# A change to a kernel

A Trainium2 kernel in raw Bass. Each change is traced through the code before it is run; then its result is given, and at the end why.

## The inputs

From the reference program:

~~~python
D_MODEL = 2048
BATCH = 1
SEQ = 256
DEPTH = 1
HEAD_DIM = 64
SCALE = HEAD_DIM ** -0.5
Q_BLOCK = 128
NORM_EPS = 1e-6
NEG = -1e30
TINY = 1e-30
DIL_GROUPS = ((128, 1), (512, 4), (2048, 16))
N_DIL_GROUPS = 3
A_HEADS = 8
A_WIDTH = A_HEADS * HEAD_DIM
B_HEADS = 16
B_KV_GROUPS = 2
B_HEADS_PER_GROUP = B_HEADS // B_KV_GROUPS
CMP_LEN = 32
CMP_STRIDE = 16
CMP_HIDDEN = 256
SEL_LEN = 64
SEL_TOPK = 16
SEL_LOCAL = 2
FORCED_SCORE = 1e6
WIN = 512
B_WIDTH = B_HEADS * HEAD_DIM
C_HEADS = 8
C_VDIM = 2 * HEAD_DIM
C_WIDTH = C_HEADS * C_VDIM
N_BUCKETS = 32
BIAS_MAX_DIST = 2048
N_BIAS_A = N_DIL_GROUPS * A_HEADS
N_BIAS_HEADS = N_BIAS_A + B_HEADS + C_HEADS
D_FF = 4 * D_MODEL
N_BRANCHES = 3
IN_SPLITS = (
    3 * N_DIL_GROUPS * A_HEADS * HEAD_DIM,
    B_HEADS * HEAD_DIM,
    6 * B_KV_GROUPS * HEAD_DIM,
    3 * B_HEADS,
    C_HEADS * 2 * HEAD_DIM,
    C_HEADS * 2 * HEAD_DIM,
    C_HEADS * C_VDIM,
    N_BRANCHES * D_MODEL,
)
IN_COLS = sum(IN_SPLITS)
def setup_inputs(seed: int = 0) -> dict:
    key = jax.random.key(seed)
    ks = jax.random.split(key, 24)
    f32 = jnp.float32
    L = DEPTH
    def w(k, shape, fan_in):
        return jax.random.normal(k, shape, f32) * fan_in ** -0.5
    def gain(k, shape):
        return 1.0 + 0.02 * jax.random.normal(k, shape, f32)
    return {
        "x": jax.random.normal(ks[0], (BATCH, SEQ, D_MODEL), f32),
        "rel_bias": 0.2 * jax.random.normal(ks[1], (N_BUCKETS, N_BIAS_HEADS), f32),
        "w_in": w(ks[2], (L, D_MODEL, IN_COLS), D_MODEL),
        "cmp_k_pos": 0.2 * jax.random.normal(ks[3], (L, CMP_LEN, HEAD_DIM), f32),
        "cmp_v_pos": 0.2 * jax.random.normal(ks[4], (L, CMP_LEN, HEAD_DIM), f32),
        "cmp_k_w1": w(ks[5], (L, CMP_LEN * HEAD_DIM, CMP_HIDDEN), CMP_LEN * HEAD_DIM),
        "cmp_k_w2": w(ks[6], (L, CMP_HIDDEN, HEAD_DIM), CMP_HIDDEN),
        "cmp_v_w1": w(ks[7], (L, CMP_LEN * HEAD_DIM, CMP_HIDDEN), CMP_LEN * HEAD_DIM),
        "cmp_v_w2": w(ks[8], (L, CMP_HIDDEN, HEAD_DIM), CMP_HIDDEN),
        "diff_lambda": 0.1 * jax.random.normal(ks[9], (L, 4, HEAD_DIM), f32),
        "diff_norm": gain(ks[10], (L, C_VDIM)),
        "w_branch_a": w(ks[11], (L, A_WIDTH, D_MODEL), A_WIDTH),
        "w_branch_b": w(ks[12], (L, B_WIDTH, D_MODEL), B_WIDTH),
        "w_branch_c": w(ks[13], (L, C_WIDTH, D_MODEL), C_WIDTH),
        "w_out": w(ks[14], (L, D_MODEL, D_MODEL), D_MODEL),
        "norm_mix_pre": gain(ks[15], (L, D_MODEL)),
        "norm_mix_post": gain(ks[16], (L, D_MODEL)),
        "norm_mlp_pre": gain(ks[17], (L, D_MODEL)),
        "norm_mlp_post": gain(ks[18], (L, D_MODEL)),
        "w_up": w(ks[19], (L, D_MODEL, D_FF), D_MODEL),
        "w_down": w(ks[20], (L, D_FF, D_MODEL), D_FF),
    }
def setup_inputs(seed=0):
    import zlib
    import numpy as np
    out = dict(_drawn_inputs(seed))
    spreads = {}
    factors = {'cmp_k_pos': 78.403,
     'diff_lambda': 3.712,
     'diff_norm': 3.6,
     'norm_mix_post': 10.626,
     'norm_mlp_pre': 36.152,
     'norm_mlp_post': 60.346,
     'cmp_v_pos': 2.842}
    for name, (base, spread) in spreads.items():
        noise = np.random.default_rng([zlib.crc32(name.encode()), seed]).standard_normal(out[name].shape)
        drawn = base * np.exp(spread * noise) if base else spread * noise
        out[name] = jnp.asarray(drawn.astype(out[name].dtype))
    for name, factor in factors.items():
        out[name] = (out[name] * factor).astype(out[name].dtype)
    return out
~~~

## The kernel

This version passes the check below. Parts that the changes do not touch are left out, as marked.

~~~python
import math
from contextlib import ExitStack
import concourse.bass as bass
from concourse import mybir
from concourse.alu_op_type import AluOpType as ALU
F32 = mybir.dt.float32
F32R = mybir.dt.float32r
ACT = mybir.ActivationFunctionType
AX = mybir.AxisListType.X
P = 128
D = 2048
SEQ = 256
HD = 64
DFF = 8192
KC = D // P
# ... lines 16 to 24 left out
NCMP = 15
# ... lines 26 to 31 left out
CH = KC // UR
# ... lines 33 to 82 left out
def trunk(nc, x, rel_bias, w_in, cmp_k_pos, cmp_v_pos, cmp_k_w1, cmp_k_w2, cmp_v_w1, cmp_v_w2, diff_lambda,
          diff_norm, w_branch_a, w_branch_b, w_branch_c, w_out, norm_mix_pre, norm_mix_post, norm_mlp_pre,
          norm_mlp_post, w_up, w_down, identity, bucket_onehot, distance_mask, block_mask, out):
    bias_table = nc.dram_tensor("bias_table", (48, 512), F32, kind="Internal").ap()
    gate_dram = nc.dram_tensor("gate_dram", (P, 12, 1024), F32, kind="Internal").ap()
    hankel = bass.AP(bias_table.tensor, 0, [[512, 48], [1, P], [1, 256]])
    ctx = ExitStack()
    sems = {}
    def sem(name):
        if name not in sems:
            sems[name] = ctx.enter_context(nc.semaphore(name))
        return sems[name]
    base = 16512
    regions = {"small": [0, 5888], "ring": [5888, 49152], "h": [55040, 32768], "u": [87808, 65536],
               "f": [153344, 59392]}
    marks = {k: v[0] for k, v in regions.items()}
    def put(region, name, shape, dt=F32, at=None):
        size = 4 * math.prod(shape[1:])
        off = marks[region] if at is None else regions[region][0] + at
        off = (off + 31) // 32 * 32
        assert off + size <= regions[region][0] + regions[region][1], (name, off + size)
        if at is None:
            marks[region] = off + size
        return nc.alloc_sbuf_tensor_at(name, shape, dt, offset=base + off)
    ident = put("small", "ident", [P, P])
    columns = put("small", "columns", [P, 64])
    ssq_parts = put("small", "ssq_parts", [P, 4, 2, 4])
    rstd_q = put("small", "rstd_q", [P, 2])
    rstd_neg = put("small", "rstd_neg", [P, 2])
    ssq = put("small", "ssq", [P, 4, 2])
    mean = put("small", "mean", [P, 4, 2])
    root = put("small", "root", [P, 4, 2])
    inv = put("small", "inv", [P, 4, 2])
    newton = put("small", "newton", [P, 4, 2])
    rstd = put("small", "rstd", [P, 4, 2])
    head_gates = put("small", "head_gates", [P, 2, 3, 16])
    negmax = put("small", "negmax", [P, 2, 8])
    sums = put("small", "sums", [P, 2, 8])
    coef = put("small", "coef", [P, 2, 4])
    rsum = put("small", "rsum", [P, 2, 4])
    a_negmax = put("small", "a_negmax", [P, 2, 24])
    a_sums = put("small", "a_sums", [P, 2, 24])
    a_min = put("small", "a_min", [P, 2, 8])
    a_w = put("small", "a_w", [P, 2, 24])
    a_ws = put("small", "a_ws", [P, 2, 24])
    a_tot = put("small", "a_tot", [P, 2, 8])
    lam2 = put("small", "lam2", [P, 4])
    neg_lam = put("small", "neg_lam", [P, 1])
    c_ssq = put("small", "c_ssq", [P, 2, 8])
    c_mean = put("small", "c_mean", [P, 2, 8])
    c_root = put("small", "c_root", [P, 2, 8])
    c_rstd = put("small", "c_rstd", [P, 2, 8])
    sub_gain = put("small", "sub_gain", [P, P])
    bmask = put("small", "bmask", [P, 2, NCMP])
    m_max = put("small", "m_max", [P, 2, 16])
    m_sum = put("small", "m_sum", [P, 2, 16])
    m_coef = put("small", "m_coef", [P, 2, 16])
    kc_diag = put("small", "kc_diag", [P, 2, 2, NCMP])
    raw = put("ring", "raw", [P, RING, UR, W])
    w_hi = put("ring", "w_hi", [P, RING, UR, W], F32R)
    w_lo = put("ring", "w_lo", [P, RING, UR, W], F32R)
    h_hi = put("h", "h_hi", [P, KC, SEQ], F32R)
    h_lo = put("h", "h_lo", [P, KC, SEQ], F32R)
    q_c = put("u", "q_c", [P, 8, SEQ])
    k_c = put("u", "k_c", [P, 8, SEQ])
# ... lines 148 to 154 stand in the diff
    cmp_t = put("u", "cmp_t", [P, 4, SEQ])
# ... lines 156 to 162 stand in the diff
    o_hi = put("u", "o_hi", [P, 20, SEQ], F32R, at=0)
    o_lo = put("u", "o_lo", [P, 20, SEQ], F32R, at=20480)
    u_hi = put("u", "u_hi", [P, 32, SEQ], F32R, at=0)
    u_lo = put("u", "u_lo", [P, 32, SEQ], F32R, at=32768)
    o_a = put("f", "o_a", [P, 3, 2, 512])
    k_a = put("f", "k_a", [P, 12, SEQ])
    q_a = put("f", "q_a", [P, 12, SEQ])
    stage = put("f", "stage", [P, 2, 2, W])
    q_pad = put("f", "q_pad", [P, 4, SEQ])
    bias = put("f", "bias", [P, 4, SEQ])
    p_t = put("f", "p_t", [P, 2, 384])
    w2k = put("f", "w2k", [P, 2, 2, HD])
    w2v = put("f", "w2v", [P, 2, HD])
    o_c = put("f", "o_c", [P, 2, 1024], at=12288)
    o_b = put("f", "o_b", [P, 2, 1024], at=24576)
    merged = put("f", "merged", [P, 2, 2, 128], at=36864 + 4096)
    dup = put("f", "dup", [P, 2, 8, 2, HD], at=0)
    rows64 = put("f", "rows64", [64, P], at=0)
    onehot = put("f", "onehot", [32, 512], at=1024)
    dmask = put("f", "dmask", [48, 512], at=3072)
    rel = put("f", "rel", [32, 48], at=5120)
    table = put("f", "table", [48, 512], at=6144)
    lam_rows = put("f", "lam_rows", [P, 4, HD], at=8192)
    lam_prod = put("f", "lam_prod", [P, 2, HD], at=9216)
    cmp_l = put("f", "cmp_l", [P, 2, 16, NCMP], at=36864 + 8192 + 4096)
    cmp_p = put("f", "cmp_p", [P, 2, 16, 32], at=36864 + 8192)
    cmp_pt = put("f", "cmp_pt", [P, 8, P], at=36864 + 4096)
    vc_diag = put("f", "vc_diag", [P, 2, 4, HD], at=36864 + 16384)
    c_square = put("f", "c_square", [P, 8, P], at=20480)
    gates_in = put("f", "gates_in", [P, 2, 3, 2, W], at=0)
    br_tmp = put("f", "br_tmp", [P, 2, W], at=24576)
    br_stage = put("f", "br_stage", [P, 2, 2, W], at=45056)
    mid = put("f", "mid", [P, 2, D], at=0)
    y = put("f", "y", [P, 2, D], at=16384)
    gain_row = put("f", "gain_row", [P, D], at=32768)
    squares = put("f", "squares", [P, W], at=53248)
    up_stage = put("f", "up_stage", [P, 2, 2, W], at=40960)
    ps = ctx.enter_context(nc.psum_tensor("ps", [P, 8, 512], F32))
    T_BANK = 6
    w_in_v = w_in.rearrange("l (c p) n -> p (l c) n", p=P)
    w_out_v = w_out.rearrange("l (c p) n -> p (l c) n", p=P)
    w_up_v = w_up.rearrange("l (c p) n -> p (l c) n", p=P)
    w_down_v = w_down.rearrange("l (c p) n -> p (l c) n", p=P)
    w_br_v = [w.rearrange("l (c p) n -> p (l c) n", p=P) for w in (w_branch_a, w_branch_b, w_branch_c)]
    BR_UNITS = [2, 4, 4]
    BR_KC = [0, 4, 12]
    def attn(kind, i, j):
        if kind == "a":
            return i * 4 + j // 2, i * 4 + j // 2, i * 8 + j
        if kind == "b":
            key = i // 2 + 2 * ((j // 2) % 2)
            return i * 2 + j // 4, key, i * 4 + (24 + 2 * (j // 4) + j % 2)
        return i * 4 + j // 2, i * 4 + j // 2, i * 4 + (40 + j // 2)
    FIRST_IT = {"a": 0, "c": 3, "b": 5}
    LOOPS = [("a", 3), ("c", 2), ("b", 4)]
    def bank_of(kind, j):
        n = j // 2 if kind == "c" else j // 4
        return n, 6 + n % 2
    def banks_before(kind):
        return {"a": 0, "c": 6, "b": 14}[kind], 4 if kind == "c" else 2
    def bank_last(kind):
        return [1, 3, 5, 7] if kind == "c" else [3, 7]
    block = ctx.enter_context(nc.Block())
    @block.sync
    def _(sp):
# ... lines 228 to 240 left out
        sp.dma_start(ident[:, :], identity).then_inc(sem("ident_loaded"), 16)
# ... lines 242 to 259 left out
        with sp.Fori(0, 2) as i:
            chunk(Pos(U0["v_c"], CH, i), w_in_v, 0, CH, i * W + C_V)
        def store_gates(c):
            sp.wait_ge(sem("gates_made"), c + 1)
            sp.dma_start(gate_dram[:, bass.ds(c, 1), :].rearrange("p a n -> p (a n)"),
                         stage[:, 0, :, :].rearrange("p t n -> p (t n)")).then_inc(sem("gates_stored"), 16)
        for c in range(2):
            chunk(Pos(U0["gate"] + CH * c), w_in_v, 0, CH, M_G + W * c)
        with sp.Fori(2, 12) as i:
            chunk(Pos(U0["gate"], CH, i), w_in_v, 0, STORE_AT, i * W + M_G)
            store_gates(i - 2)
            chunk(Pos(U0["gate"] + STORE_AT, CH, i), w_in_v, UR * STORE_AT, CH - STORE_AT, i * W + M_G, s0=STORE_AT)
        def load_gates(n, b):
            sp.wait_ge(sem("gates_stored"), 16 * (4 * b + n + 1))
            wait(sp, sem("merge_done"), n - 1)
            sp.dma_start(gates_in[:, n % 2, b, :, :].rearrange("p t n -> p (t n)"), gate_dram[:, 4 * b + n, :]
                         ).then_inc(sem(f"gates_loaded{n % 2}_{b}"), 16)
        for n in range(4):
            gates_at = {4: [(0, 2)] if n else [], 6: [] if n else [(0, 2)], 7: [(1, 0)], 9: [(1, 1)]}
            for b in range(3):
                for j in range(BR_UNITS[b]):
                    before = sum(BR_UNITS[:b]) + j
                    chunk(Pos(U0["branch"] + 10 * n + before), w_br_v[b], UR * j, 1, W * n, s0=(10 * n + before) % RING)
                    if n == 0 and before == 2:
                        store_gates(10)
                    if n == 0 and before == 3:
                        sp.wait_ge(sem("o_split_lo"), 10)
                        load_gates(0, 0)
                    if n == 0 and before == 5:
                        load_gates(0, 1)
                    if n == 1 and before == 1:
                        store_gates(11)
                    for ahead, branch in gates_at.get(before, ()):
                        if n + ahead < 4:
                            load_gates(n + ahead, branch)
        with sp.Fori(0, 4) as i:
            chunk(Pos(U0["out"], CH, i), w_out_v, 0, CH, i * W)
        def up(h, i):
            for c in range(2):
                chunk(Pos(U0[f"up{h}"] + CH * c, 2 * CH, i), w_up_v, 0, CH, i * (2 * W) + (h * DFF // 2 + W * c))
        def down(h, i):
            chunk(Pos(U0[f"down{h}"], 16, i), w_down_v, 32 * h, 16, i * W)
        for h in range(2):
            with sp.Fori(0, 4) as i:
                up(h, i)
            with sp.Fori(0, 4) as i:
                down(h, i)
        for b in range(4):
            sp.wait_ge(sem("result_ready"), 2 * b + 2)
            sp.dma_start(out[0].rearrange("(t p) n -> p t n", p=P)[:, :, W * b:W * b + W],
                         mid[:, :, W * b:W * b + W]).then_inc(sem("stored"), 16)
        sp.wait_ge(sem("stored"), 64)
    @block.gpsimd
    def _(pool):
        pool_count = pool.alloc_register("pool_count")
        def load(dst, src, name="const_loaded"):
            pool.dma_start(dst, src).then_inc(sem(name), 16)
        load(onehot[:, :], bucket_onehot)
        load(dmask[:, :], distance_mask)
        load(rel[:, :], rel_bias)
        load(bmask[:, :, :], block_mask)
        load(lam_rows[:, :, :], bass.AP(diff_lambda.tensor, 0, [[0, P], [HD, 4], [1, HD]]))
        load(sub_gain[:, :], bass.AP(diff_norm.tensor, 0, [[0, P], [1, P]]))
# ... lines 323 to 328 stand in the diff
            for j in range(8):
                tile, _, row = attn(kind, i, j)
                half = slice(64 * (j % 2), 64 * (j % 2) + 64)
                behind = held(pool, pool_count, (m0 + j).count(-3))
                pool.wait_ge(sem("pad_zero"), 1)
                wait(pool, sem("scores_ready"), behind)
                pool.tensor_copy(q_pad[half, j % 4, :], src[half, bass.ds(tile, 1), :].rearrange("p a n -> p (a n)")
                                 ).then_inc(sem("query_ready"), 1)
                pool.wait_ge(sem("table_stored"), 16)
                wait(pool, sem("logits_ready"), behind)
                pool.dma_start(bias[:, j % 4, :], hankel[bass.ds(row, 1)].rearrange("a p n -> (a p) n")).then_inc(
                    sem(f"bias_loaded{j % 4}"), 16)
        def cmp_weights(i):
            for dst, src in ((w1k, cmp_k_w1), (w1v, cmp_v_w1)):
                pool.dma_start(dst[:, bass.ds(i * 4, 4), :], src.rearrange("l (c p) n -> p (l c) n", p=P)[
                    :, bass.ds(i * 4, 4), :]).then_inc(sem("w1_loaded"), 16)
        for name, n in (("tevac_v", T0["gate"]), ("tevac_s", T0["gate"])):
            pool.wait_ge(sem(name), n)
        for kind, n in LOOPS:
            queries_and_bias(kind, 0)
            if kind == "b":
                pool.wait_ge(sem("pv_done"), 8 * FIRST_IT["b"])
                cmp_weights(0)
            with pool.Fori(1, n) as i:
                queries_and_bias(kind, i)
                if kind == "b":
                    cmp_weights(i)
        pool.wait_ge(sem("pv_done"), 72)
        w2_k = cmp_k_w2.rearrange("l (c p) n -> p (l c) n", p=P)
        for a in range(2):
            pool.dma_start(w2k[:, :, a, :], w2_k).then_inc(sem("w2_loaded"), 16)
        pool.dma_start(w2v[:, :, :], cmp_v_w2.rearrange("l (c p) n -> p (l c) n", p=P)).then_inc(sem("w2_loaded"), 16)
        pool.memset(kc_diag[:, :, :, :], 0.0).then_inc(sem("cmp_zero"), 1)
        pool.memset(hid_v[:, :, :, :, :], 0.0).then_inc(sem("cmp_zero"), 1)
        pool.memset(vc_diag[:, :, :, :], 0.0).then_inc(sem("cmp_zero"), 1)
        pool.memset(cmp_p[:, :, :, :], 0.0).then_inc(sem("cmp_zero"), 1)
        pool.wait_ge(sem("gates_stored"), 16 * 12)
        pool.dma_start(gain_row[:, :], bass.AP(norm_mix_post.tensor, 0, [[0, P], [1, D]])).then_inc(sem("gain_loaded"), 16)
        pool.wait_ge(sem("merge_done"), 4)
        for t in range(2):
            pool.dma_start(mid[:, t, :], x[0, t * P:(t + 1) * P, :]).then_inc(sem("x_again"), 16)
        pool.wait_ge(sem("evac_v"), V0["up0"])
        pool.dma_start(gain_row[:, :], bass.AP(norm_mlp_post.tensor, 0, [[0, P], [1, D]])).then_inc(sem("gain_loaded"), 16)
    @block.tensor
    def _(pe):
        def unit(u, slot, hi, lo, kc, pair, cols=W, first=False, last=False, free=None):
            pe.wait_ge(sem("lo_ready"), u.count(1))
            for t in range(2):
                if free is not None:
                    for name, value in free[t]:
                        wait(pe, sem(name), value)
                acc = ps[:, 2 * pair + t, 0:cols]
                for k in range(UR):
                    tok = slice(t * P, (t + 1) * P)
                    a, b = first and k == 0, last and k == UR - 1
                    pe.matmul(acc, hi[:, kc + k, tok], w_hi[:, slot, k, 0:cols], start=a, stop=False)
                    pe.matmul(acc, hi[:, kc + k, tok], w_lo[:, slot, k, 0:cols], start=False, stop=False)
                    mm = pe.matmul(acc, lo[:, kc + k, tok], w_hi[:, slot, k, 0:cols], start=False, stop=b)
                if last and t == 0:
                    mm.then_inc(sem("half_done"), 1)
            mm.then_inc(sem("unit_used"), 1)
        def chunk(u, n, hi, lo, kc, pair, cols=W, s0=0, between=(), free=None, before_last=None):
            for j in range(n):
# ... lines 392 to 398 left out
        def transposed(t, source, ready):
# ... lines 400 to 403 left out
            for q in range(4):
                for h in range(2):
                    tr = pe.transpose(ps[:, T_BANK + q // 2, 256 * (q % 2) + P * h:256 * (q % 2) + P * h + P],
                                      source(q, h), ident[:, :])
            tr.then_inc(sem("transposed"), 1)
        def first_chunk(k, u, src, ready, free, also=None):
            def pair(g):
                ready(g)
                wait(pe, sem(f"h_lo{k}"), 2 * (g - 3))
                for c in range(2):
                    for t in range(2):
                        kc = 2 * g + c
                        tr = pe.transpose(ps[:, 2 + g % 4, 256 * c + P * t:256 * c + P * t + P],
                                          src[:, t, kc * P:(kc + 1) * P], ident[:, :])
                tr.then_inc(sem(f"h_t{k}"), 1)
# ... lines 419 to 430 left out
        def columns_transpose():
            pe.wait_ge(sem("columns_loaded"), 16 * 4)
            pe.transpose(ps[:, 7, 0:64], rows64[:, :], ident[0:64, 0:64]).then_inc(sem("columns_t"), 1)
# ... lines 434 to 476 left out
        def maps(kind, i):
            it = FIRST_IT[kind]
            m0 = Pos(8 * it, 8, i)
            keys = {"a": k_a, "b": k_b, "c": k_c}[kind]
            ob0, ob_n = banks_before(kind)
            def scores(j):
                _, tile, _ = attn(kind, i, j)
                wait(pe, sem("query_ready"), (m0 + j).count(1))
                wait(pe, sem("logits_ready"), (m0 + j).count(-1))
                key = keys[:, bass.ds(tile, 1), :].rearrange("p a n -> p (a n)")
                pe.matmul(ps[:, 2 + j % 2, 0:P], q_pad[:, j % 4, 0:P], key[:, 0:P], start=True, stop=True)
                pe.matmul(ps[:, 2 + j % 2, P:3 * P], q_pad[:, j % 4, P:2 * P], key, start=True,
                          stop=True).then_inc(sem("scores_ready"), 1)
            def transposes(j):
                half = Pos(4 * it, 4, i) + j // 2
                wait(pe, sem("probs_ready"), (m0 + j).count(1))
                wait(pe, sem(f"pt_copied{j % 2}"), half.count())
                for b in range(3):
                    tr = pe.transpose(ps[:, 4 + j % 2, b * P:(b + 1) * P], logits[:, j % 4, b * P:(b + 1) * P],
                                      ident[:, :])
                tr.then_inc(sem("pt_ready"), 1)
            def outputs(j):
                half = Pos(4 * it, 4, i) + j // 2
                n, bank = bank_of(kind, j)
                wait(pe, sem(f"pt_copied{j % 2}"), half.count(1))
                if j == 0 or bank_of(kind, j - 1)[0] != n:
                    wait(pe, sem("o_taken"), (Pos(ob0, ob_n, i) + n).count(-1))
                if kind == "a":
                    at = j % 4
                    val = [v_a[:, s, bass.ds(i * 512 + 64 * j, 64)] for s in range(2)]
                elif kind == "b":
                    at = j % 4
                    val = [v_b[:, s, (j // 2) % 2, bass.ds((i // 2) * 64, 64)] for s in range(2)]
                else:
                    at = j % 2
                    val = [v_c[:, s, bass.ds(i * 512 + 128 * (j // 2), 128)] for s in range(2)]
                n_out = 128 if kind == "c" else 64
                o = [ps[:, bank, 256 * t + n_out * at:256 * t + n_out * at + n_out] for t in range(2)]
                pe.matmul(o[0], p_t[:, j % 2, 0:P], val[0], start=True, stop=True)
                pe.matmul(o[1], p_t[:, j % 2, P:2 * P], val[0], start=True, stop=False)
                pe.matmul(o[1], p_t[:, j % 2, 2 * P:3 * P], val[1], start=False, stop=True).then_inc(
                    sem("pv_done"), 1)
            u = Pos(U0["gate"] + CH * it, CH, i)
            for s in range(-1, CH):
                if s >= 0:
                    unit(u + s, s % RING, h_hi, h_lo, UR * s, 0, W, s == 0, s == CH - 1,
                         gates_free(Pos(it, 1, i)) if s == 0 else None)
                for j in range(8):
                    if SCORES_AT[j] + 1 == s:
                        transposes(j)
                for j in range(8):
                    if SCORES_AT[j] + 2 == s:
                        outputs(j)
                for j in range(8):
                    if SCORES_AT[j] == s:
                        scores(j)
        def gates_free(c):
            first = isinstance(c.count(), int) and c.count() == 0
            e = Pos(S0["gate"] + 2 * c.k, 2 * c.per, c.i)
            return [[("evac_v", V0["gate"])] if first else [("evac_s", e.count(-1))], [("evac_s", e.count())]]
        for kind, n in LOOPS:
            maps(kind, 0)
            with pe.Fori(1, n) as i:
                maps(kind, i)
        def compress_first(v):
# ... lines 542 to 558 stand in the diff
            pe.wait_ge(sem("gelu_ready"), 3)
            for hc in range(2):
                pe.matmul(ps[:, 3, 0:30], w2k[:, hc, :, :].rearrange("p a n -> p (a n)"), hid_k[:, hc, :],
                          start=hc == 0, stop=hc == 1)
            for g in range(2):
                for hc in range(2):
                    mm = pe.matmul(ps[:, 3, 64 + 64 * g:128 + 64 * g],
                                   hid_v[:, hc, g, :, :].rearrange("p a n -> p (a n)"), w2v[:, hc, :],
                                   start=hc == 0, stop=hc == 1)
            mm.then_inc(sem("compressed_mm"), 1)
        def cmp_scores():
            pe.wait_ge(sem("compressed"), 1)
            pe.wait_ge(sem("o_split_lo"), 6)
            for t in range(2):
                for h in range(8):
                    mm = pe.matmul(ps[:, 4 + t, 2 * NCMP * h:2 * NCMP * (h + 1)], q_b[:, h, t * P:(t + 1) * P],
                                   kc_diag[:, h // 4, :, :].rearrange("p a n -> p (a n)"), start=True, stop=True)
            mm.then_inc(sem("cmp_scores"), 1)
        def cmp_transposes():
            pe.wait_ge(sem("cmp_probs"), 1)
            for n in range(8):
                t, q = n // 4, n % 4
                tr = pe.transpose(ps[:, 6 + n // 4, P * (n % 4):P * (n % 4) + P],
                                  cmp_p[:, t, 4 * q:4 * q + 4, :].rearrange("p a n -> p (a n)"), ident[:, :])
            tr.then_inc(sem("cmp_pt"), 1)
        def cmp_outputs():
            pe.wait_ge(sem("cmp_pt_copied"), 1)
            for n in range(8):
                t, q = n // 4, n % 4
                mm = pe.matmul(ps[:, 2 + 2 * t + q // 2, 256 * (q % 2):256 * (q % 2) + 256], cmp_pt[:, n, :],
                               vc_diag[:, q // 2, :, :].rearrange("p a n -> p (a n)"), start=True, stop=True)
            mm.then_inc(sem("cmp_pv"), 1)
        def output_transposes(q):
            g, bank = O_PAIRS[q], O_BANKS[q]
            pe.wait_ge(sem("a_summed" if g < 2 else "b_ready" if g < 6 else "c_ready"), 2 if g < 2 else 1)
            if bank in (6, 7):
                pe.wait_ge(sem("o_taken"), 22)
            before = [k for k in range(q) if O_BANKS[k] == bank]
            wait(pe, sem("o_split_lo"), before[-1] + 1 if before else 0)
            for c in range(2):
                b = 2 * g + c
                for t in range(2):
                    src = (o_a[:, 0, t, P * b:P * b + P] if b < 4 else
                           o_b[:, t, P * (b - 4):P * (b - 3)] if b < 12 else o_c[:, t, P * (b - 12):P * (b - 11)])
                    tr = pe.transpose(ps[:, bank, 256 * c + P * t:256 * c + P * t + P], src, ident[:, :])
            tr.then_inc(sem("o_transposed"), 1)
        pe_steps = {0: [lambda: compress_first(0)], 1: [lambda: compress_first(1)], 3: [hidden_transposes], 5: [compress2], 7: [cmp_scores], 11: [cmp_transposes],
                    13: [cmp_outputs]}
        for q, n in enumerate(O_AT):
            pe_steps.setdefault(n, []).append(lambda q=q: output_transposes(q))
        for n in range(NSTEP):
            c, s = divmod(n, CH)
            unit(Pos(U0["gate"] + 72 + n), s % RING, h_hi, h_lo, UR * s, 0, W, s == 0, s == CH - 1,
                 gates_free(Pos(9 + c)) if s == 0 else None)
            for f in pe_steps.get(n, ()):
                f()
        pe.wait_ge(sem("o_split_lo"), 10)
        pe.wait_ge(sem("evac_s"), S0["branch"])
        for n in range(4):
            for b in range(3):
                before = sum(BR_UNITS[:b])
                t = Pos(T0["branch"] + n - 1)
                between = [] if (n == 0 or b != 1) else [
                    lambda t=t, n=n: transposed(t, lambda q, h: br_stage[:, (n - 1) % 2, h, q * P:(q + 1) * P],
# ... lines 623 to 667 left out
    def _(act):
# ... lines 669 to 700 left out
        def first_chunk(k, u, src, ready):
# ... lines 702 to 715 left out
            for j in range(CH):
# ... lines 717 to 722 left out
                square(k, t, slice(b, b + 1), src[:, t, W * b:W * b + W]).then_inc(sem(f"squared{k}"), 1)
# ... lines 724 to 730 left out
        act.activation(root[:, 1, :], ident[:, 0:2], ACT.Sqrt).then_inc(sem("root_table"), 1)
# ... lines 732 to 743 left out
        def values(name, i, dst, after=None):
# ... lines 745 to 761 left out
        chunk(u2, CH, after=tiles(t + 1, q_b, 4))
# ... lines 763 to 913 left out
    def _(dve):
# ... lines 915 to 950 left out
        def rstd_first(k, name, value):
            dve.wait_ge(sem(name), value)
            chain(f"rstd_steps{k}", [
                lambda: dve.tensor_reduce(ssq[:, k, :], ssq_parts[:, k, :, :], AX, ALU.add),
                lambda: dve.tensor_scalar(mean[:, k, :], ssq[:, k, :], 1.0 / D, EPS, ALU.mult, ALU.add)])
        def rstd_second(k):
            dve.wait_ge(sem(f"root{k}"), 1)
            a, b, c, n = inv[:, k, :], newton[:, k, :], rstd[:, k, :], mean[:, k, :]
            chain(f"rstd_steps{k}", [
# ... lines 960 to 962 left out
                lambda: dve.tensor_scalar(b, b, -0.5, 1.5, ALU.mult, ALU.add),
# ... lines 964 to 990 left out
        def make_table():
            dve.wait_ge(sem("table_mm"), 1)
            dve.tensor_tensor(table[:, :], ps[0:48, 6, :], dmask[:, :], ALU.add).then_inc(sem("table_ready"), 1)
# ... lines 994 to 996 left out
        for n in range(2):
            dve.tensor_tensor_reduce(lam_prod[:, n, :], lam_rows[:, 2 * n, :], lam_rows[:, 2 * n + 1, :], 1.0, 0.0,
                                     ALU.mult, ALU.add, lam2[:, n:n + 1]).then_inc(sem("lam_steps"), 1)
# ... lines 1000 to 1011 left out
        def values(name, i, dst, after=None):
# ... lines 1013 to 1016 left out
        dve.scalar_tensor_tensor(neg_lam[:, :], lam2[:, 3:4], -LAM_INIT, lam2[:, 2:3], ALU.add, ALU.subtract).then_inc(
# ... lines 1018 to 1039 left out
        chunk(u2, CH, after=tiles(t + 1, q_b, 4))
# ... lines 1041 to 1054 left out
        chain("bgate_steps", [
            lambda: dve.tensor_scalar(head_gates[:, :, :, :], head_gates[:, :, :, :], 1.0, None, ALU.add),
# ... lines 1057 to 1061 left out
        def gate_plus(c):
            dve.wait_ge(sem("evac_s"), Pos(S0["gate"] + 2, 2, c).count())
            dve.tensor_scalar(stage[:, 0, :, :], stage[:, 0, :, :], 1.0, None, ALU.add).then_inc(sem("gate_plus1"), 1)
# ... lines 1065 to 1076 left out
        def blocks():
            for v in range(2):
                for g in range(2):
                    for par in range(2):
                        half = slice(64 * par, 64 * par + 64)
                        t = cmp_t[half, 2 * v + g, :]
                        src = bass.AP(t.tensor, t.offset + par, [list(t.ap[0]), [2, KC], [CSTRIDE, NCMP]])
                        pos = columns[half, 32 + 16 * v:48 + 16 * v].rearrange("p (c a) -> p c a", a=1)
                        dve.tensor_tensor(blocks_t[half, v, :, NCMP * g:NCMP * g + NCMP], src,
                                          pos.to_broadcast([64, KC, NCMP]), ALU.add).then_inc(sem("blocks_ready"), 1)
# ... lines 1087 to 1089 left out
        def maps(kind, i, extra=None):
# ... lines 1091 to 1094 left out
            def add_bias(j):
# ... lines 1096 to 1101 left out
                dve.tensor_tensor_reduce(logits[:, j % 4, 0:P], ps[:, 2 + j % 2, 0:P], bias[:, j % 4, P - 1::-1], -1.0,
                                         3.0e38, ALU.add, ALU.min, negmax[:, 0, j:j + 1])
                dve.tensor_tensor_reduce(logits[:, j % 4, P:3 * P], ps[:, 2 + j % 2, P:3 * P], bias[:, j % 4, ::-1],
                                         -1.0, 3.0e38, ALU.add, ALU.min, negmax[:, 1, j:j + 1]).then_inc(
# ... lines 1106 to 1110 left out
            def take(j):
# ... lines 1112 to 1143 left out
                dve.tensor_tensor(dst, merged[:, :, 0, :], merged[:, :, 1, :], ALU.add).then_inc(sem("o_taken"), 1)
# ... lines 1145 to 1154 left out
                    if SCORES_AT[j] == s:
                        add_bias(j)
                for j in ends:
                    if SCORES_AT[j] + 3 == s:
                        take(j)
                if s >= 0 and not (isinstance(before, int) and before < 0):
                    gate_part(before, s)
                for f in (extra or {}).get(s, ()):
                    f()
            for j in ends:
                if SCORES_AT[j] + 3 >= CH:
                    take(j)
        def a_first():
            dve.wait_ge(sem("o_taken"), 6)
            w = a_w[:, :, :].rearrange("p t (g h) -> p t g h", g=3)
            chain("a_steps", [
                lambda: dve.tensor_reduce(a_min[:, :, :], a_negmax[:, :, :].rearrange("p t (g h) -> p t h g", g=3), AX,
                                          ALU.min),
                lambda: dve.tensor_tensor(w, a_negmax[:, :, :].rearrange("p t (g h) -> p t g h", g=3),
                                          a_min[:, :, :].rearrange("p t (a h) -> p t a h", a=1).to_broadcast(
                                              [P, 2, 3, 8]), ALU.subtract)])
        def a_second():
            dve.wait_ge(sem("a_exp"), 1)
            w = a_w[:, :, :].rearrange("p t (g h) -> p t g h", g=3)
            ops = [
                lambda: dve.tensor_tensor(a_ws[:, :, :], a_w[:, :, :], a_sums[:, :, :], ALU.mult),
                lambda: dve.tensor_reduce(a_tot[:, :, :], a_ws[:, :, :].rearrange("p t (g h) -> p t h g", g=3), AX,
                                          ALU.add),
                lambda: dve.reciprocal(a_tot[:, :, :], a_tot[:, :, :]),
                lambda: dve.tensor_tensor(w, w, a_tot[:, :, :].rearrange("p t (a h) -> p t a h", a=1).to_broadcast(
                    [P, 2, 3, 8]), ALU.mult)]
            chain("a_steps", ops)
        def a_scale(g):
            o = o_a[:, g, :, :].rearrange("p t (h n) -> p t h n", n=HD)
            chain("a_steps", [lambda: dve.tensor_tensor(o, o, a_w[:, :, 8 * g:8 * g + 8].rearrange(
                "p t (h a) -> p t h a", a=1).to_broadcast([P, 2, 8, HD]), ALU.mult)])
        def a_sum(g):
            add = dve.tensor_tensor(o_a[:, 0, :, :], o_a[:, 0, :, :], o_a[:, g, :, :], ALU.add)
            add.then_inc(sem("a_summed"), 1)
            dve.wait_ge(sem("a_summed"), g)
        c_heads = o_c[:, :, :].rearrange("p t (h n) -> p (t h) n", n=P)
        def c_squares(t):
            dve.wait_ge(sem("o_taken"), 14)
            chain("c_steps", [lambda: dve.tensor_tensor(c_square[:, :, :], c_heads[:, 8 * t:8 * t + 8, :],
                                                        c_heads[:, 8 * t:8 * t + 8, :], ALU.mult)])
        def c_sums(t):
            chain("c_steps", [lambda: dve.tensor_reduce(c_ssq[:, t, :], c_square[:, :, :], AX, ALU.add)])
            if t == 1:
                chain("c_steps", [lambda: dve.tensor_scalar(c_mean[:, :, :], c_ssq[:, :, :], 1.0 / P, EPS, ALU.mult,
                                                            ALU.add)])
        def c_second():
            dve.wait_ge(sem("c_root"), 1)
            flat = lambda a: a[:, :, :].rearrange("p t h -> p (t h)")
            chain("c_steps", [
                lambda: dve.reciprocal(flat(c_rstd), flat(c_root)),
                lambda: dve.tensor_tensor(flat(c_ssq), flat(c_rstd), flat(c_rstd), ALU.mult),
                lambda: dve.tensor_tensor(flat(c_ssq), flat(c_ssq), flat(c_mean), ALU.mult),
                lambda: dve.tensor_scalar(flat(c_ssq), flat(c_ssq), -0.5, 1.5, ALU.mult, ALU.add),
                lambda: dve.tensor_tensor(flat(c_rstd), flat(c_rstd), flat(c_ssq), ALU.mult),
                lambda: dve.tensor_scalar(flat(c_rstd), flat(c_rstd), 1.0 - LAM_INIT, None, ALU.mult),
                lambda: dve.tensor_tensor(c_heads, c_heads, flat(c_rstd).rearrange("p (h a) -> p h a", a=1)
                                          .to_broadcast([P, 16, P]), ALU.mult)])
            dve.tensor_tensor(c_heads, c_heads, sub_gain[:, :].rearrange("p (a n) -> p a n", a=1)
# ... lines 1218 to 1229 stand in the diff
                lambda: dve.tensor_scalar(a, a, -50.0, None, ALU.max)])
        def gelu_second():
            dve.wait_ge(sem("gelu_exp"), 1)
            h, e = hid[:, 0, :], hid[:, 2, :]
            chain("gelu_steps", [
                lambda: dve.tensor_scalar(e, e, 1.0, None, ALU.add),
                lambda: dve.reciprocal(e, e)])
            dve.tensor_tensor(hid_k[:, :, :].rearrange("p a n -> p (a n)"), h[:, 0:60], e[:, 0:60], ALU.mult).then_inc(
                sem("gelu_ready"), 1)
            dve.wait_ge(sem("cmp_zero"), 4)
            chain("gelu_steps", [lambda: dve.tensor_tensor(h[:, 60:120], h[:, 60:120], e[:, 60:120], ALU.mult)])
            for g in range(2):
                dve.tensor_copy(hid_v[:, :, g, :, 0:NCMP], h[:, 60:120].rearrange(
                    "p (c g n) -> p c g n", c=2, g=2)[:, :, g, :].rearrange("p c (a n) -> p c a n", a=1)
                    .to_broadcast([P, 2, 4, NCMP])).then_inc(sem("gelu_ready"), 1)
        def compressed():
            dve.wait_ge(sem("compressed_mm"), 1)
            for q in range(4):
                part = slice(32 * q, 32 * q + 32)
                dve.tensor_copy(vc_diag[part, :, q, :], ps[part, 3, 64:192].rearrange("p (g n) -> p g n", g=2))
            for a in range(2):
                part = slice(64 * a, 64 * a + 64)
                last = dve.tensor_copy(kc_diag[part, :, a, :], ps[part, 3, 0:30].rearrange("p (g n) -> p g n", g=2))
            last.then_inc(sem("compressed"), 1)
        def cmp_first():
            dve.wait_ge(sem("cmp_scores"), 1)
            for t in range(2):
                last = dve.tensor_tensor(
                    cmp_l[:, t, :, :], ps[:, 4 + t, 0:16 * NCMP].rearrange("p (h n) -> p h n", h=16),
                    bmask[:, t, :].rearrange("p (a n) -> p a n", a=1).to_broadcast([P, 16, NCMP]), ALU.add)
            last.then_inc(sem("cmp_steps"), 1)
            dve.wait_ge(sem("cmp_steps"), 1)
            done["cmp_steps"] = 1
            l4 = cmp_l[:, :, :, :].rearrange("p t h n -> p (t h) n")
            mx = m_max[:, :, :].rearrange("p t h -> p (t h)")
            chain("cmp_steps", [
                lambda: dve.tensor_reduce(mx, l4, AX, ALU.max),
                lambda: dve.tensor_scalar(mx, mx, 0.5 * NEG, None, ALU.max),
                lambda: dve.tensor_tensor(l4, l4, mx.rearrange("p (h a) -> p h a", a=1).to_broadcast([P, 32, NCMP]),
                                          ALU.subtract)])
        def cmp_second():
            dve.wait_ge(sem("cmp_exp"), 1)
            l4 = cmp_l[:, :, :, :].rearrange("p t h n -> p (t h) n")
            sm = m_sum[:, :, :].rearrange("p t h -> p (t h)")
            chain("cmp_steps", [
                lambda: dve.tensor_reduce(sm, l4, AX, ALU.add),
                lambda: dve.tensor_scalar(sm, sm, TINY, None, ALU.max),
                lambda: dve.reciprocal(sm, sm),
                lambda: dve.tensor_tensor(m_coef[:, :, :], m_sum[:, :, :], head_gates[:, :, 0, :], ALU.mult)])
            dve.tensor_tensor(cmp_p[:, :, :, 0:NCMP].rearrange("p t h n -> p (t h) n"), l4,
                              m_coef[:, :, :].rearrange("p t (h a) -> p (t h) a", a=1).to_broadcast([P, 32, NCMP]),
                              ALU.mult).then_inc(sem("cmp_probs"), 1)
        def cmp_third():
            dve.wait_ge(sem("cmp_pt"), 1)
            dve.tensor_copy(cmp_pt[:, :, :].rearrange("p (b a) n -> p b (a n)", b=2), ps[:, 6:8, :]).then_inc(
                sem("cmp_pt_copied"), 1)
        def cmp_fourth():
            dve.wait_ge(sem("cmp_pv"), 1)
            for t in range(2):
                o = o_b[:, t, :].rearrange("p (b n) -> p b n", b=2)
                last = dve.tensor_tensor(o, ps[:, 2 + 2 * t:4 + 2 * t, :], o, ALU.add)
            last.then_inc(sem("b_ready"), 1)
        maps("a", 0)
# ... lines 1293 to 1315 left out
        def merge(n, b):
# ... lines 1317 to 1329 left out
            add = dve.tensor_tensor(whole, whole, br_tmp[:, :, :], ALU.add)
            add.then_inc(sem("merge_done" if b == 2 else "merge_steps"), 1)
# ... lines 1332 to 1355 left out
        def residual(k, b, ready):
            for t in range(2):
                cols = slice(W * b, W * b + W)
                dve.scalar_tensor_tensor(mid[:, t, cols], y[:, t, cols], rstd[:, k, t:t + 1], mid[:, t, cols],
                                         ALU.mult, ALU.add).then_inc(sem(ready), 1)
# ... lines 1361 to 1389 left out
        def down(h, i):
# ... lines 1391 to 1396 left out
            def evacuate(t):
# ... lines 1398 to 1405 left out
                dve.tensor_tensor(part, ps[:, t, :], part, ALU.add).then_inc(sem("evac_v"), 1)
# ... lines 1407 to 1427 left out
def _constants():
# ... lines 1429 to 1441 left out
    seen = (np.arange(NCMP) * CSTRIDE + 31)[None, :] <= t[:, None]
    blocks = np.where(seen, 0.0, NEG).astype(np.float32).reshape(2, P, NCMP).transpose(1, 0, 2)
# ... lines 1444 to 1463 left out
~~~

## The check

Each version is built for the chip and then run in the instruction-level simulator with its race detector on. The run must end, and the outputs must be finite and agree with the reference within bounds. A version can fail by a data race, a semaphore race, a deadlock, NaN or inf, wrong values, a read of memory that it has not written, or a refusal by the build. The simulator fills memory that was never written with NaN and refuses most reads of bytes that still belong to an earlier tile.

## Change 1, to the kernel above

~~~diff
--- before.py
+++ after.py
@@ -148,7 +148,7 @@
     v_c = put("u", "v_c", [P, 2, 1024])
     v_a = put("u", "v_a", [P, 2, 1536])
     logits = put("u", "logits", [P, 4, 384])
-    blocks_t = put("u", "blocks_t", [P, 2, KC, 2 * NCMP])
+    blocks_t = put("u", "blocks_t", [P, 2, KC, 32])
     q_b = put("u", "q_b", [P, 8, SEQ])
     k_b = put("u", "k_b", [P, 4, SEQ])
     v_b = put("u", "v_b", [P, 2, 2, P])
@@ -156,7 +156,7 @@
     x_in = put("u", "x_in", [P, 2, D], at=0)
     w1k = put("u", "w1k", [P, KC, 256], at=0)
     w1v = put("u", "w1v", [P, KC, 256], at=16384)
-    hid_rows = put("f", "hid_rows", [2 * NCMP, 2, 256], at=4096)
+    hid_rows = put("f", "hid_rows", [P, 2, 256], at=4096)
     hid = put("u", "hid", [P, 3, 8 * NCMP], at=43008)
     hid_k = put("u", "hid_k", [P, 2, 2 * NCMP], at=43008 + 1536)
     hid_v = put("u", "hid_v", [P, 2, 2, 4, 32], at=40960)
@@ -323,6 +323,8 @@
         pool.wait_ge(sem("table_ready"), 1)
         pool.dma_start(bias_table, table[:, :]).then_inc(sem("table_stored"), 16)
         pool.memset(q_pad[:, :, :], 0.0).then_inc(sem("pad_zero"), 1)
+        pool.memset(blocks_t[:, :, :, 2 * NCMP:32], 0.0).then_inc(sem("blocks_zero"), 1)
+        pool.wait_ge(sem("blocks_zero"), 1)
         def queries_and_bias(kind, i):
             src = {"a": q_a, "b": q_b, "c": q_c}[kind]
             m0 = Pos(8 * FIRST_IT[kind], 8, i)
@@ -542,17 +544,18 @@
             if v == 0:
                 pe.wait_ge(sem("w1_loaded"), 2 * 4 * 16)
                 pe.wait_ge(sem("blocks_ready"), 8)
+                pe.wait_ge(sem("blocks_zero"), 1)
             for c in range(KC):
-                mm = pe.matmul(ps[0:2 * NCMP, 2 + v, 0:256], blocks_t[:, v, c, :], (w1k, w1v)[v][:, c, :],
-                               start=c == 0, stop=c == KC - 1)
+                strip = slice(32 * (c % 4), 32 * (c % 4) + 32)
+                mm = pe.matmul(ps[strip, 2 + v, 0:256], blocks_t[:, v, c, :], (w1k, w1v)[v][:, c, :],
+                               start=c < 4, stop=c >= KC - 4)
             mm.then_inc(sem("hidden_rows"), 1)
         def hidden_transposes():
             pe.wait_ge(sem("hidden_copied"), 1)
             for v in range(2):
                 for hc in range(2):
-                    at = 2 * NCMP * (2 * v + hc)
-                    tr = pe.transpose(ps[:, 2, at:at + 2 * NCMP], hid_rows[:, v, hc * P:(hc + 1) * P],
-                                      ident[0:2 * NCMP, 0:2 * NCMP])
+                    at = P * (2 * v + hc)
+                    tr = pe.transpose(ps[:, 2, at:at + P], hid_rows[:, v, hc * P:(hc + 1) * P], ident[:, :])
             tr.then_inc(sem("hidden_mm"), 1)
         def compress2():
             pe.wait_ge(sem("w2_loaded"), 48)
@@ -1218,12 +1221,13 @@
                               .to_broadcast([P, 16, P]), ALU.mult).then_inc(sem("c_ready"), 1)
         def hidden_copy():
             dve.wait_ge(sem("hidden_rows"), 2)
-            dve.tensor_copy(hid_rows[:, :, :], ps[0:2 * NCMP, 2:4, 0:256]).then_inc(sem("hidden_copied"), 1)
+            dve.tensor_copy(hid_rows[:, :, :], ps[:, 2:4, 0:256]).then_inc(sem("hidden_copied"), 1)
         def gelu_first():
             dve.wait_ge(sem("hidden_mm"), 1)
             h, a = hid[:, 0, :], hid[:, 1, :]
             chain("gelu_steps", [
-                lambda: dve.tensor_copy(h, ps[:, 2, 0:120]),
+                lambda: dve.tensor_reduce(h.rearrange("p (a n) -> p a n", a=4), ps[:, 2, :].rearrange(
+                    "p (a q n) -> p a n q", a=4, q=4)[:, :, 0:2 * NCMP, :], AX, ALU.add),
                 lambda: dve.tensor_tensor(a, h, h, ALU.mult),
                 lambda: dve.tensor_scalar(a, a, 0.044715, 1.0, ALU.mult, ALU.add),
                 lambda: dve.tensor_tensor(a, a, h, ALU.mult),
~~~

### Trace

**Step 1. Hunks.**
- `blocks_t` goes from `[P,2,KC,30]` to `[P,2,KC,32]` in region "u"; `q_b`, `k_b`, `v_b` and `cmp_t` follow it.
- `hid_rows` goes from 30 to 128 partitions, "f" at 4096.
- Pool gains a memset of `blocks_t[..., 30:32]` that increments `blocks_zero`, then a wait on it.
- PE waits on `blocks_zero`. The 16 compression matmuls per `v` go to four 32-partition strips of bank 2+v.
- The four transposes become 128 wide and fill bank 2.
- `hidden_copy` copies all partitions of banks 2 and 3.
- The copy into `h` becomes a reduce over four strips.

**Step 2. Space in "u".** The limit is 65536 bytes per partition. The sum runs: q_c 8192, k_c 16384, v_c 24576, v_a 36864, logits 43008. `blocks_t` is 2·16·32·4 = 4096, reaching 47104. Then q_b 55296, k_b 59392, v_b 61440, cmp_t 65536. The region start 87808 is 32·2744 and all sizes are multiples of 32, so no padding is added. The assert uses `<=`, so the exact fit is accepted.

**Step 3. Aliases in "u".** Do fixed offsets now meet shifted tensors? `x_in` ends at 16384 and `w1v` at 32768. `hid_v` is 40960..43008, over logits only. `hid` is 43008..44448 and `hid_k` 44544..44784, both inside `blocks_t` before and after. The shifted tensors begin at 47104, above these. `o_lo` ends at 40960. `u_hi` and `u_lo` already spanned the region to 65536. Nothing new meets q_b.

**Step 4. Aliases of `hid_rows`.** It is 2·256·4 = 2048 bytes, 4096..6144, unchanged in bytes but now on all partitions. `o_a` group g takes 4096 bytes, so this lies in group 1. `a_sum(1)` reads that group on DVE over all 128 partitions, including the 30 that the old copy overwrote. The growth therefore adds no instruction pair that did not already share bytes. The place of `a_sum` in the schedule is left out. `output_transposes` reads `o_a[:, 0, ...]`, bytes 0..4096, disjoint. `gates_in` slots reach 4096 only in `load_gates(0, 1)`, which follows `sp.wait_ge(sem("o_split_lo"), 10)`. The producers of that count are unseen, but the same bytes on partitions 0..29 were already guarded by it.

**Step 5. Who writes the new columns of `blocks_t`?** `blocks()` writes `NCMP*g : NCMP*g+NCMP`: columns 0..14 for g=0, 15..29 for g=1. Columns 30 and 31 come from the memset alone, pattern `[P,2,16,2]` fp32 in SBUF, legal for GpSimd. DVE writes and Pool writes are disjoint bytes, so their order is free. PE reads both after `blocks_ready` 8 (2·2·2 increments) and `blocks_zero` 1. The semaphore has one increment and is never cleared. The v=1 call comes later in the PE stream and inherits the waits.

Could the late memset land over `hid`? DVE writes `hid` only after `hidden_mm`, which follows PE's wait on `blocks_zero`. That chain closes it. Nothing printed uses 43008..47104 earlier on.

**Step 6. Pool neighbours.** The memset sits after the `q_pad` memset, with a wait satisfied by its own completion. The preceding wait, `table_ready`, does not depend on `blocks_zero`, and PE meets its new wait only after all maps. No cycle forms.

**Step 7. Matmul operands.** lhsT is `[128, 32]`, rhs `[128, 256]`, output `[32, 256]`, 1 KiB in one bank. Strips start at 0, 32, 64, 96. Is 96 legal? The Trainium skill on TensorE gives the column tile from the output's start partition, at 0/32/64/96, and reports 4×4 packing measured. With K=128 the row start is 0. The operand is legal by that rule; how the builder derives the tile position is not printed.

**Step 8. Accumulation by hand.** c=0,1,2,3 have start true, each on its own strip. c=4 returns to strip 0 with start false and adds; c=7 adds to strip 3; c=12..15 have stop true. Four groups are open in one bank: does c=1's start clear strip 0's bits? The Trainium skill on PSUM limits the clear to the bank times the 32-partition quadrants written, and calls groups in different quadrants independent. Strip q holds the sum over c ≡ q mod 4, with c matched in `w1k`/`w1v`. No term is lost or repeated.

**Step 9. Completion and bank use.** Only c=15 increments `hidden_rows`. The other strips' last matmuls, c=12..14, are earlier; the skill says MATMULs complete in program order, so one increment covers them. Different column tiles may use one bank at once, and all have the same row tile.

Banks 2 and 3 previously held scores, read by `add_bias` on every partition; the new strips widen the old 0..29 footprint but face the same readers. PE has also waited for `probs_ready` of those maps before their transposes. `O_BANKS` and `O_AT` are left out, but each output transpose into bank 2 or 3 covers columns 0..511 on all partitions and already shared the old compression bytes.

**Step 10. Copy and transposes.** `hidden_copy` reads `ps[:, 2:4, 0:256]`; strips cover partitions 0..127 in both banks, so no unwritten word is read. Rows 30 and 31 of each strip are products of zeros with finite weights. It signals `hidden_copied` before PE rewrites bank 2. The transposes take `[128,128]` with full `ident`; `at` is 0, 128, 256, 384, ending exactly at 512. `hidden_mm` follows the last one.

Does the wider write catch another bank 2 reader? The first user after the copy is `gelu_first`, behind `hidden_mm`. `compress2` writes bank 3, already copied out, after `gelu_ready` 3.

**Step 11. The reduce.** Column 128a + 32q + n holds strip q, block n, with a = 2v+hc. `"p (a q n) -> p a n q"` with a=4, q=4 gives n=32; the slice leaves `[P,4,30,4]`, strides 128, 1, 32. Reducing the innermost yields `[P,4,30]`. For a=1, n=0 it adds columns 128, 160, 192, 224 into h[30], the old position of v=0, hc=1. For a=3, n=29 it adds 413, 445, 477, 509 into h[119]. One PSUM fp32 input on VectorE is legal, and three free dimensions equal those of the `a_min` reduce. The result is the full 16-chunk sum, regrouped in fp32. Inside `chain`, whose body is left out, its place as first link before `h*h` is unchanged.

**Step 12. Weighing.** No fault has followed from the printed lines. The riskiest new access is the interleaved accumulation in four quadrants of one bank, including start partition 96; `start=c < 4` with the per-quadrant clear closes it. The next is the exact 65536-byte fit, closed by `<=`. The residual risks are a builder limit on strip 96 and unseen schedule lines. The forecast is that the version passes.

Verdict before the run: it passes the check (chance of passing: 86 in 100).

### Result

The version passed the check. It also gave the right result on a Trainium2 chip.

## Why change 1 passed

A near version failed with a data race:

~~~text
RaceCondition: Serialization hazard (Pool instruction with Q7 core 4 writing SBUF partitions 64-79 then Pool instruction with Q7 core 0 writing SBUF partitions 64-79): the earlier instruction is Pool instruction #13 and engine Pool is only synchronized with Pool instructions through #12 when the current instruction issues; two Q7 cores both reading, or both writing, the same 16 SBUF partitions at the same time can corrupt data and hang the Pool engine (seen on trn2 hardware). Make the Pool engine wait for the earlier instruction's completion before it issues the current one.
Earlier instruction:
[cut]
~~~

From that version to this one:

~~~diff
--- before.py
+++ after.py
@@ -325,4 +325,5 @@
         pool.memset(q_pad[:, :, :], 0.0).then_inc(sem("pad_zero"), 1)
         pool.memset(blocks_t[:, :, :, 2 * NCMP:32], 0.0).then_inc(sem("blocks_zero"), 1)
+        pool.wait_ge(sem("blocks_zero"), 1)
         def queries_and_bias(kind, i):
             src = {"a": q_a, "b": q_b, "c": q_c}[kind]
~~~

The place most easily broken is the Pool queue. The new `pool.memset(blocks_t[:, :, :, 2 * NCMP:32], 0.0)` starts at partition 0, so core 4 writes partitions 64-79. In `queries_and_bias`, odd `j` gives `half` = 64 to 128, a copy starting at partition 64, where core 0 serves 64-79. The buffers differ, but two cores would write the same 16 partitions together.

The copy's own `pool.wait_ge(sem("pad_zero"), 1)` covers only the earlier `q_pad` memset. The near version lacked `pool.wait_ge(sem("blocks_zero"), 1)`. Its message has Pool synchronized through #12 while #13 is open. Likely #13 is the `blocks_t` memset and the later instruction the `j` = 1 copy into `q_pad`. The added wait makes Pool hold until that memset completes. The rule comes from the message. The GPSIMD page adds that Pool order is no barrier between cores, though it speaks of stale reads.

The arithmetic holds too. The four strips are different quadrants of one bank, so by the PSUM page `start=c < 4` clears only each strip's own bits. The reduce reads column 128a + 32q + n and adds the four partial sums. `blocks_t` at 4096 bytes makes region "u" exactly 65536.

The trace in hindsight. Step 8 decided the numeric half soundly, with steps 2, 10 and 11. The Pool hazard was missed: step 6 looked at the neighbours but only for a cycle, and described the wait as "satisfied by its own completion" without naming the copy starting at partition 64 that needs it.

Step 4 is false in "`gates_in` slots reach 4096 only in `load_gates(0, 1)`": `load_gates(2, 1)` also writes 4096..8192, since 2 % 2 is 0; it comes later, so the conclusion stands.

Steps 4, 9 and 11 rested partly on left-out schedule lines, `O_BANKS`, `O_AT` and the body of `chain`. The result settles that the builder accepts the strip starting at 96 and the exact fit; the chip run gave the right values.

To carry over. When a Pool memset is added before Pool copies that start at another partition, map each instruction's cores from its start partition and find a Pool wait or an explicit drain that covers the memset's completion, even where the buffers differ.
